# A change to a kernel

A Trainium2 kernel in raw Bass. Each change is traced through the code before it is run; then its result is given, and at the end why.

## The inputs

From the reference program:

~~~python
D_MODEL = 1024
BATCH = 1
SEQ = 256
DEPTH = 1
MIX_WIDTH = D_MODEL
FNET_WIDTH = MIX_WIDTH // 2
FNET_GROUPS = 4
FNET_GROUP_DIM = FNET_WIDTH // FNET_GROUPS
HEAD_DIM = 64
N_Q_HEADS = (MIX_WIDTH - FNET_WIDTH) // HEAD_DIM
N_KV_HEADS = 2
GQA_GROUP = N_Q_HEADS // N_KV_HEADS
ATTN_WIDTH = N_Q_HEADS * HEAD_DIM
KV_WIDTH = N_KV_HEADS * HEAD_DIM
IN_WIDTH = FNET_WIDTH + ATTN_WIDTH + 2 * KV_WIDTH
D_FF = 2752
GRID_W = 64
AXIS_DIM = HEAD_DIM // 2
ROPE_THETA = 10000.0
Q_BLOCK = 128
EPS = 1e-6
DEPTH_2 = 2
N_A = DEPTH_2 // 2
N_B = DEPTH_2 - N_A
CONV_W = 3
N_HEADS = 8
HEAD_DIM_2 = D_MODEL // N_HEADS
BLOCK = 256
TOPK = 3
Q_CHUNK = 32
ROT_DIM = HEAD_DIM_2 // 4
ROPE_THETA_2 = 500000.0
MEM_LEN = 256
MEM_HEADS = 4
MEM_HEAD_DIM = D_MODEL // MEM_HEADS
D_FF_2 = ((8 * D_MODEL + 3 * 256 - 1) // (3 * 256)) * 256
_drawn_inputs = setup_inputs
def setup_inputs(seed=0):
    out = dict(first_inputs(seed))
    for name, value in second_inputs(seed + 1).items():
        if name != "x":
            out[name + "_2"] = value
    return out
def setup_inputs(seed=0):
    import zlib
    import numpy as np
    out = dict(_drawn_inputs(seed))
    spreads = {}
    factors = {'fnet_b': 2.73,
     'q_norm': 8.0,
     'k_norm': 8.0,
     'norm_mem_2': 8.0,
     'norm_memkv_2': 8.0,
     'norm_ffn_2': 3.566,
     'norm_final_2': 2.799,
     'kv_norm_2': 8.0}
    for name, (base, spread) in spreads.items():
        noise = np.random.default_rng([zlib.crc32(name.encode()), seed]).standard_normal(out[name].shape)
        drawn = base * np.exp(spread * noise) if base else spread * noise
        out[name] = __import__('jax').numpy.asarray(drawn.astype(out[name].dtype))
    for name, factor in factors.items():
        out[name] = (out[name] * factor).astype(out[name].dtype)
    return out
~~~

## The kernel

This version passes the check below. Parts that the changes do not touch are left out, as marked.

~~~python
from contextlib import ExitStack
import numpy as np
import concourse.bass as bass
from concourse import mybir
F32 = mybir.dt.float32
F32R = mybir.dt.float32r
I32 = mybir.dt.int32
ALU = mybir.AluOpType
ACT = mybir.ActivationFunctionType
AX = mybir.AxisListType
P = 128
S = 256
D = 1024
KB = D // P
KP = KB // 2
NT = S // P
TILE = 16
RING = 3
FF = 22
LAST = 2752 % P
EPS = 1e-6
GQ_DIM, MEM_DIM, MOBA_DIM = 64, 256, 128
GQ_HEADS = 10
MEM0 = [("v", 0), ("q", 0), ("q", 1), ("q", 2), ("q", 3), ("v", 1), ("v", 2), ("v", 3)]
MOBA = [("k", 0), ("k", 1), ("v", 0), ("q", 0), ("q", 1), ("k", 2), ("q", 2), ("v", 1), ("k", 3), ("q", 3), ("v", 2), ("v", 3),
# ... lines 26 to 28 left out
PARTS = {"gqa": GQA, "mem0": MEM0, "moba": MOBA, "mem1": MEM1}
# ... lines 30 to 57 left out
PAIR, ROT, EMPTIED = {}, {}, {}
_r, _emptied = 0, {}
for _name, _pairs in PAIRS:
    if _name not in ADD:
        ROT[_name] = _r
    for _j, _p in enumerate(_pairs):
# ... lines 64 to 67 left out
        else:
            _r += 1
            _emptied[_p] = ("drained", _r)
AHEAD = {"gqa": 1, "mem0": 4, "moba": 5, "mem1": 3}
PIECES = {
    "gqa": {0: ([(1, 0, 3)], [(1, 3, 6)]), 1: ([], [(1, 6, 8), (2, 0, 1)]), 2: ([], [(2, 1, 4)]), 3: ([], [(2, 4, 7)]),
# ... lines 74 to 76 left out
    "moba": {0: ([(5, 0, 8)], [(6, 0, 8)]), 1: ([], [(7, 0, 8)]), 2: ([], [(8, 0, 8)]), 3: ([], [(9, 0, 8), (10, 0, 6)]),
             4: ([], [(10, 6, 8), (11, 0, 5)]), 5: ([], [(11, 5, 8), (12, 0, 5)]), 6: ([], [(12, 5, 8), (13, 0, 4)]),
             7: ([], [(13, 4, 8)])},
# ... lines 80 to 86 stand in the diff
           ("fnet_b", 4), ("q_norm", 1), ("k_norm", 1)]
CONSTS = [("head_ones", 2), ("ident", P), ("axial_cos", S), ("axial_sin", S), ("causal", P), ("inv_freq", 1)]
# ... lines 89 to 97 left out
FCOL, NF = columns(FOURIER)
SUMS = ["x0", "mem", "mix", "ffn2", "mix0", "mem0", "ffn0", "mix1", "mem1", "ffn1", "final"]
# ... lines 100 to 105 stand in the diff
UNITS = {"gqa": 8, "mem0": 4, "moba": 8, "mem1": 4}
UNIT0 = {"gqa": 0, "mem0": 8, "moba": 12, "mem1": 20}
SCALE = {"gqa": GQ_DIM ** -0.5, "mem0": MEM_DIM ** -0.5, "moba": MOBA_DIM ** -0.5, "mem1": MEM_DIM ** -0.5}
# ... lines 109 to 114 left out
HALVES_SWAPPED = [(i + 16) % 32 for i in range(32)]
# ... lines 116 to 118 left out
def program(nc, weights, x_t, mem_t, vectors, consts, fourier, fnet_w, positions, out_t):
    ctx = ExitStack()
    with ctx:
        def sb(name, shape, dt=F32):
            return ctx.enter_context(nc.sbuf_tensor(name, shape, dt))
        def sem(name):
            return ctx.enter_context(nc.semaphore(name))
# ... lines 126 to 128 left out
        work = sb("work", [P, KB, S])
# ... lines 130 to 132 left out
        q_t = sb("q_t", [P, KB, S])
        k_t = sb("k_t", [P, KB, S])
# ... lines 135 to 140 left out
        m_cos = sb("m_cos", [32, S])
        m_sin = sb("m_sin", [32, S])
        pos = m_cos[:].bitcast(I32)
        r_x = sb("r_x", [P, S])
        r_m = sb("r_m", [P, S])
        r_1 = sb("r_1", [P, S])
        r_2 = sb("r_2", [P, S])
        diag = sb("diag", [P, NT, P])
        scratch = sb("scratch", [P, 8, S])
        rest_s = [sb(f"rest{i}", [P, 2, S]) for i in range(3)]
        small = sb("small", [P, 2, 4, NT])
        root = sb("root", [P, 3, 2 * GQ_HEADS])
# ... lines 153 to 158 stand in the diff
        probs_t = [scratch[:, 4 + 2 * i:6 + 2 * i, :] for i in range(2)]
        conv_s = [scratch[:, 0:2, :], scratch[:, 2:4, :]]
        tap_s = scratch[:, 4:6, :]
        mem = k_t[:]
        gv_t, gk_t, f_w = q_t[:, 4, :], q_t[:, 5, :], q_t[:, 6:8, :].rearrange("p a (b d) -> p (a b) d", d=P)
# ... lines 164 to 166 left out
        bank = ctx.enter_context(nc.psum_tensor("bank", [P, 8, 2 * S], F32))
        acc = [bank[:, 4 + i, :].rearrange("p (a s) -> p a s", a=2) for i in range(4)]
        stat = acc[3]
# ... lines 170 to 180 left out
        def both(t, n=2, rows=P):
            return t.rearrange("p (o s) -> p o s", o=1).to_broadcast([rows, n, S])
        def rows_of(tile, k0, k1):
            return tile.rearrange("p (m k) c -> p m k c", m=2)[:, :, k0:k1, :]
        def pair(b):
            return slice(2 * b, 2 * b + 2)
        landed = [sem(f"weights_landed{i}") for i in range(RING)]
        start_landed = [sem(f"start_landed{i}") for i in range(KP + 2 * (RING - 1))]
        start_hi, start_lo = sem("start_hi"), sem("start_lo")
        x_landed = [sem(f"x_landed{b}") for b in range(KP)]
        vec_landed, mem_landed, const_landed = sem("vec_landed"), sem("mem_landed"), sem("const_landed")
        fourier_landed = sem("fourier_landed")
        ones_set, pads_set = sem("ones_set"), sem("pads_set")
        weight_hi, weight_lo = sem("weight_hi"), sem("weight_lo")
        tile_done = sem("tile_done")
        rest_copied, drained = sem("rest_copied"), sem("drained")
        acc_done = sem("acc_done")
        gated, whole, h_rounded, h_split = sem("gated"), sem("whole"), sem("h_rounded"), sem("h_split")
        added = sem("added")
        rounded, split_done = sem("rounded"), sem("split_done")
        squared, folded, summed = sem("squared"), sem("folded"), sem("summed")
        factor, spread, spread_taken = sem("factor"), sem("spread"), sem("spread_taken")
        linked = sem("linked")
        trig_ready, trig_done = sem("trig_ready"), sem("trig_done")
        qk_squared, qk_sum, qk_root, qk_spread, qk_normed, qk_done = (
            sem(n) for n in ("qk_squared", "qk_sum", "qk_root", "qk_spread", "qk_normed", "qk_done"))
        v_turned, v_copied = sem("v_turned"), sem("v_copied")
        f_feat, f_feat_copied, f_seq, f_seq_copied, f_out, f_rounded, f_split = (
            sem(n) for n in ("f_feat", "f_feat_copied", "f_seq", "f_seq_copied", "f_out", "f_rounded", "f_split"))
        a_scores, a_max, a_exp, a_probs, a_turned, a_turned_copied, a_out, a_rounded, a_split = (
            sem(n) for n in ("a_scores", "a_max", "a_exp", "a_probs", "a_turned", "a_turned_copied", "a_out",
                             "a_rounded", "a_split"))
# ... lines 213 to 220 stand in the diff
        FOURIER_DMAS = 4 * 16
        def landings(t):
# ... lines 223 to 227 left out
        def plan(kind):
            units = []
            for n in range(UNITS[kind]):
                if kind == "gqa":
                    b, half = GQ_UNITS[n]
                    rows = slice(half * GQ_DIM, (half + 1) * GQ_DIM)
                    units.append(dict(q=[q_t[rows, b, :]], k=[gk_t[rows, :]], v=[v_s[:, :, 0:P]],
                                      rows=rows, blocks=(4 + b, 5 + b), causal=False))
                elif kind == "moba":
                    units.append(dict(q=[q_t[:, n, :]], k=[k_t[:, n, :]], v=[v_s[:, :, n * P:(n + 1) * P]],
                                      rows=slice(0, P), blocks=(n, n + 1), causal=True, v_tile=MOBA.index(("v", n // 2))))
                else:
                    parts = PARTS[kind]
                    units.append(dict(q=[q_t[:, 2 * n + i, :] for i in range(2)],
                                      k=[k_t[:, 2 * n + i, :] for i in range(2)],
                                      v=[v_s[:, :, (2 * n + i) * P:(2 * n + i + 1) * P] for i in range(2)],
                                      rows=slice(0, P), blocks=(2 * n, 2 * n + 2), causal=False,
# ... lines 245 to 252 stand in the diff
        @block.sync
        def _(sp):
            for b in range(KP):
                sp.dma_start(rows_of(raw[0][:], 2 * b, 2 * b + 2), rows_of(weights[0], 2 * b, 2 * b + 2)).then_inc(start_landed[b], 16)
                sp.dma_start(x[:, pair(b), :], x_t[:, pair(b), :]).then_inc(x_landed[b], 16)
# ... lines 258 to 276 left out
            sp.dma_start(mem, mem_t).then_inc(mem_landed, 16)
# ... lines 278 to 288 left out
            sp.wait_ge(a_scores, UNIT0["mem0"] + UNITS["mem0"])
            sp.dma_start(mem, mem_t).then_inc(mem_landed, 16)
            tiles(FIRST["gu2"] + 4, FIRST["down2"])
            down_tiles(2)
            tiles(FIRST["moba"], FIRST["down3"])
            down_tiles(3)
            for b in range(KP):
                sp.wait_ge(out_ready, b + 1)
                sp.dma_start(out_t[:, pair(b), :], work[:, pair(b), :]).then_inc(stored, 16)
            sp.wait_ge(stored, 16 * KP)
        @block.gpsimd
        def _(pool):
# ... lines 301 to 315 stand in the diff
                    for k in (2 * p, 2 * p + 1):
                        pool.tensor_scalar(x[:, k, :], x[:, k, :], v("final_norm", k), None, ALU.mult).then_inc(x_scaled, 1)
                    pool.wait_ge(x_scaled, 3 * p + 2)
                    pool.tensor_tensor(x[:, pair(p), :], x[:, pair(p), :], both(r_1[:]), ALU.mult).then_inc(x_scaled, 1)
                    pool.wait_ge(tap_whole, 2 * (p + 1))
                    pool.tensor_tensor(tap_s, tap_s, both(r_x[:]), ALU.mult).then_inc(tap_scaled, 1)
            for i, name in enumerate(FOLDED):
                for b in (1, 2):
                    pool.wait_ge(squared, KP * SUM[name] + b + 1)
                    if b > 1:
                        pool.wait_ge(folded, 2 * i + 1)
# ... lines 327 to 334 stand in the diff
                return pe.matmul(out, hi, a.rearrange("p a s -> p (a s)"), start=first, stop=False, skip_group_check=True)
            def with_rest(out, lo, a, last):
                return pe.matmul(out[:, S:2 * S], lo, a[:, 0, :], start=False, stop=last, skip_group_check=True)
            def square_tile(t, out, a, ready=None, beside={}, in_parts=False, ks=(0, KB), ms=2, cuts=()):
# ... lines 339 to 384 left out
            def sums(name, ks=None):
                pe.wait_ge(ones_set, 2)
                if SUM[name]:
                    pe.wait_ge(spread_taken, SUM[name])
                cols = 2 if name == "mix0" else 1
                at = acc[0] if name == "final" else stat
                blocks = [0, 1, 6, 7] if name in FOLD else list(range(KB))
                if name in FOLD:
                    pe.wait_ge(folded, 2 * (FOLD[name] + 1))
                for k in blocks[slice(*ks) if ks else slice(None)]:
                    if name not in FOLD and k % 2 == 0 or k == 6:
                        pe.wait_ge(squared, KP * SUM[name] + k // 2 + 1)
                    for n in range(NT):
                        mm = pe.matmul(at[:, 0, cols * n:cols * (n + 1)], work[:, k, n * P:(n + 1) * P],
                                       weigh[:, k, 0:cols], start=k == 0 and n == 0, stop=k == KB - 1, skip_group_check=True)
                if not ks or ks[1] == len(blocks):
                    mm.then_inc(summed, 1)
            def spread_diagonal(count, half, at=stat):
                pe.wait_ge(factor, count)
                for t in range(NT):
# ... lines 405 to 414 stand in the diff
                t0 = FIRST[phase]
                for j in range(FF):
# ... lines 417 to 421 left out
                    elif in_parts:
                        ready = lambda k: {0: [(start_lo, KP - 1 + j)], KB // 2: [(weight_lo, j + 1)]}.get(k, [])
                    square_tile(t0 + j, banks_for(phase, j), xn, ready=ready, in_parts=in_parts,
                                beside=norm(name, n == 0).get(j, {}), ms=1 if j == FF - 1 and n < 2 else 2,
                                cuts=((2, 4, 6) if j == 0 else (4,)) if in_parts else (6,) if j == 0 else ())
            def down(n_ffn, norm_name, beside={}):
# ... lines 428 to 443 left out
                def pass_begins(d):
                    if d:
                        pe.wait_ge(spread_taken, SUM[norm_name] + 1)
# ... lines 447 to 472 left out
            def part(kind, j, ks=(0, KB), **more):
                what = PARTS[kind][j][0]
# ... lines 475 to 480 left out
                    value_tile(t, out, src, ks=ks, beside=more.get("beside", {}))
                else:
                    square_tile(t, out, src, ks=ks, **more)
            def attention(kind):
                u0, units = UNIT0[kind], plan(kind)
                def pieces(n, i):
                    for j, k0, k1 in PIECES[kind].get(n, ([], []))[i]:
                        part(kind, j, ks=(k0, k1))
                def scores(*ns):
                    for n in ns:
                        u, a = u0 + n, units[n]
                        if u >= 2:
                            pe.wait_ge(a_exp, u - 1)
# ... lines 494 to 504 stand in the diff
                        keys = (t + 1) * P if units[ns[0]]["causal"] else S
                        for i in range(len(units[ns[0]]["q"])):
                            for n in ns:
                                a = units[n]
                                mm = pe.matmul(acc[(u0 + n) % 2][:, t, 0:keys], a["q"][i][:, t * P:(t + 1) * P],
                                               a["k"][i][:, 0:keys], start=i == 0, stop=i == len(a["q"]) - 1)
                    mm.then_inc(a_scores, len(ns))
                for j in range(AHEAD[kind]):
                    if PAIR[kind, j] == C:
                        pe.wait_ge(drained, ROT[kind] + j + 1)
                paired = kind == "gqa"
# ... lines 516 to 520 left out
                for n, a in enumerate(units):
# ... lines 522 to 536 left out
                    if "v_tile" in a:
                        pe.wait_ge(drained, ROT[kind] + a["v_tile"] + 1)
# ... lines 539 to 571 left out
            def feature_sums(g):
                pe.wait_ge(drained, ROT["w_in"] + 4 + g // 2)
# ... lines 574 to 578 left out
            for j in range(5):
                square_tile(FIRST["w_in"] + j, banks_for("w_in", j), xn, ready=operand("mix") if j == 0 else None,
                            beside={**norm("mix"), 3: {5: head_sums}, 4: {4: head_factors}}.get(j, {}))
# ... lines 582 to 587 left out
            for g in range(4):
# ... lines 589 to 598 left out
                part("gqa", 0, ks=((2, 3), (3, 4), (4, 6), (6, 8))[g])
# ... lines 600 to 604 left out
                pe.matmul(acc[3][:, 1, :], f_w[:, g, :], probs_t[g % 2][:, 0, :], start=True, stop=True).then_inc(f_out, 1)
            attention("gqa")
            residual("w_out", lambda k: [(f_split, 4)] if k == 0 else [(a_split, UNIT0["gqa"] + 2 * (k - 3))] if k >= 4 else [])
            gate_up(1, "ffn2")
# ... lines 609 to 615 stand in the diff
            def memory_attention(layer):
                kind = f"mem{layer}"
                first = PARTS[kind].index(("q", 0))
                for j in range(AHEAD[kind]):
                    part(kind, j, **(dict(ready=operand(kind)) if j == first else {}), beside=norm(kind).get(j - first, {}))
                attention(kind)
                residual(f"mem_o{layer}", lambda k: [(a_split, UNIT0[kind] + k // 2 + 1)])
            memory_attention(0)
            gate_up(2, "ffn0")
            down(2, "ffn0")
            for j in range(AHEAD["moba"]):
                part("moba", j, **({0: dict(ready=operand("kv")), 3: dict(ready=operand("mix1"))}.get(j, {})),
                     beside=norm("mix1").get(j, {}))
# ... lines 629 to 636 left out
        def _(act):
# ... lines 638 to 648 left out
            def rest(name, j, col=None, factors=0):
                i, src = ROT[name] + j, pair_banks(name, j)[:, :, S:2 * S]
                act.wait_ge(tile_done, FIRST[name] + j + 1)
                if i >= 3:
                    act.wait_ge(drained, i - 2)
                if col is None:
                    act.activation(rest_s[i % 3][:], src, ACT.Copy).then_inc(rest_copied, 1)
                else:
                    act.wait_ge(factor, factors)
                    for n in range(NT):
                        e = act.activation(rest_s[i % 3][:, n, :], src[:, n, :], ACT.Copy, scale=col[:, n:n + 1])
                    e.then_inc(rest_copied, 1)
            def rest_part(kind, j):
                what = PARTS[kind][j][0]
# ... lines 663 to 671 stand in the diff
                e.then_inc(rounded, 1)
            def square_pair(b, src):
                act.activation(work[:, pair(b), :], src[:, pair(b), :], ACT.Square).then_inc(squared, 1)
            def stream_pair(b, write, gain, name):
# ... lines 676 to 678 left out
                if b == 0:
                    act.wait_ge(summed, SUM[name])
# ... lines 681 to 686 left out
            def gate_up(n):
                phase = f"gu{n}"
                t0 = FIRST[phase]
                for j in range(FF):
# ... lines 691 to 700 left out
                    act.wait_ge(drained, ROT[phase] + j + 1)
# ... lines 702 to 704 left out
                    if n == 0 and j == 3:
                        act.wait_ge(mem_landed, 16)
                        act.wait_ge(summed, SUM["mem"])
                        for b in range(KP):
                            square_pair(b, mem)
            def down(n, gain, name, at_3=None):
# ... lines 711 to 718 left out
                after(t0 + FF // 2 - 2)
                stream_pair(2, write, gain, name)
# ... lines 721 to 727 stand in the diff
                    if u >= 2:
# ... lines 729 to 734 stand in the diff
                def pieces(n, i):
                    for j in ended(kind, n, i):
# ... lines 737 to 741 left out
                for n, a in enumerate(units):
                    u = u0 + n
# ... lines 744 to 748 left out
                    if a["causal"]:
                        act.activation(probs_t[u % 2][:, 0, :], acc[2][:, 0, :], ACT.Copy)
                        act.activation(probs_t[u % 2][:, 1, P:S], acc[2][:, 1, P:S], ACT.Copy).then_inc(a_turned_copied, 1)
                    else:
                        act.activation(probs_t[u % 2], acc[2], ACT.Copy).then_inc(a_turned_copied, 1)
# ... lines 754 to 760 left out
                    act.activation(h[a["rows"], b0:b1, 0, :], acc[3][a["rows"], 0:b1 - b0, :], ACT.Copy).then_inc(a_rounded, 1)
# ... lines 762 to 782 left out
            for j in range(3):
                rest("w_in", j)
                after(FIRST["w_in"] + j)
                act.wait_ge(drained, ROT["w_in"] + j + 1)
# ... lines 787 to 799 left out
            act.activation(v_s[:, :, 0:P], acc[3][:, 0, :].rearrange("p (t d) -> p t d", t=NT), ACT.Copy).then_inc(v_copied, 1)
            for g in range(4):
# ... lines 802 to 808 left out
                act.activation(h[:, g, 0, :], acc[3][:, 1, :], ACT.Identity, bias=v("fnet_b", g)).then_inc(f_rounded, 1)
# ... lines 810 to 816 left out
            def trig():
                act.wait_ge(trig_ready, 1)
                act.activation(m_sin[:], scratch[0:32, 6, :], ACT.Sin).then_inc(trig_done, 1)
                act.activation(m_cos[:], scratch[0:32, 7, :], ACT.Sin).then_inc(trig_done, 1)
            down(1, "gain2", "mix0", trig)
            for p in range(KP):
                for m in range(2):
# ... lines 824 to 829 left out
                    act.activation(tap_s[:, m, :], z_s[:, m, 2:S + 2], ACT.Copy, scale=v("conv_w", 2 * KB + k)).then_inc(tap_begun, 1)
# ... lines 831 to 833 left out
                act.activation(h[:, pair(p), 0, :], tap_s, ACT.Copy).then_inc(y_rounded, 1)
# ... lines 835 to 871 left out
        def _(dve):
            links = [0]
            def link(e):
                links[0] += 1
                e.then_inc(linked, 1)
                dve.wait_ge(linked, links[0])
# ... lines 878 to 891 left out
            def add_pair(write, b, scale):
# ... lines 893 to 900 left out
                dve.scalar_tensor_tensor(x[:, pair(b), :], out[:, :, 0:S], scale, x[:, pair(b), :], ALU.mult, ALU.add).then_inc(added, 1)
# ... lines 902 to 911 left out
            def inverse_root(n, done=None):
# ... lines 913 to 915 left out
                for step in range(ROOT_STEPS):
                    link(dve.tensor_tensor(t, y, y, ALU.mult))
                    link(dve.scalar_tensor_tensor(t, t, -0.5, m, ALU.mult, ALU.mult))
                    e = dve.scalar_tensor_tensor(y, t, 1.5, y, ALU.add, ALU.mult)
                    if done is not None and step == ROOT_STEPS - 1:
                        e.then_inc(done, 1)
                    else:
                        link(e)
            def on_diagonal(col):
                for t in range(NT):
                    e = dve.tensor_scalar(diag[:, t, :], c("ident"), col[:, t:t + 1], None, ALU.mult)
                e.then_inc(factor, 1)
            def factors(name, col, at=stat):
# ... lines 929 to 938 stand in the diff
                i = ROT[name] + j
                dve.wait_ge(rest_copied, i + 1)
                e = dve.tensor_tensor(dst, pair_banks(name, j)[:, :, 0:S], rest_s[i % 3][:], ALU.add)
                if told is None:
                    link(e)
                else:
                    e.then_inc(told, 1)
            def scaled(name, j, dst, r):
                whole_of(name, j, dst)
                dve.tensor_tensor(dst, dst, both(r), ALU.mult).then_inc(drained, 1)
            def gate_up(n, name):
                phase = f"gu{n}"
                t0 = FIRST[phase]
                def scaled_halves(j):
# ... lines 953 to 959 left out
                    e.then_inc(drained, 1)
# ... lines 961 to 964 left out
                def rest(j, rows=P):
                    dve.wait_ge(h_rounded, FF * n + j + 1)
                    dve.tensor_tensor(h[0:rows, j, 1, :], gu_s[j % 3][0:rows, 0, :], h[0:rows, j, 0, :].bitcast(F32),
                                      ALU.subtract).then_inc(h_split, 1)
# ... lines 969 to 985 left out
            def down(n, gain, name, scale, between={}):
# ... lines 987 to 997 left out
                add_pair(write, 3, scale)
# ... lines 999 to 1002 left out
            def part(kind, j):
                what, i = PARTS[kind][j]
                of_memory = what == "m" if kind == "moba" else what != "q"
                if what == "v":
                    col, src, at = col_m if of_memory else col_x, pair_banks(kind, j), ROT[kind] + j
                    dve.wait_ge(rest_copied, at + 1)
                    for n in range(NT):
# ... lines 1010 to 1033 stand in the diff
                    dve.wait_ge(a_scores, u + 1)
                    if a["causal"]:
                        own = [acc[u % 2][:, t, t * P:(t + 1) * P] for t in range(NT)]
                        dve.tensor_tensor(own[0], own[0], c("causal"), ALU.add)
                        link(dve.tensor_tensor(own[1], own[1], c("causal"), ALU.add))
                        for t in range(NT):
                            e = dve.tensor_reduce(top[:, t:t + 1], acc[u % 2][:, t, 0:(t + 1) * P], AX.X, ALU.max)
# ... lines 1041 to 1047 stand in the diff
                    link(dve.reciprocal(small[:, u % 2, 3, :], small[:, u % 2, 2, :]))
                    for t in range(NT):
# ... lines 1050 to 1053 left out
                def rest(n):
                    u, a = u0 + n, units[n]
                    b0, b1 = a["blocks"]
                    dve.wait_ge(a_rounded, u + 1)
                    dve.tensor_tensor(h[a["rows"], b0:b1, 1, :], acc[3][a["rows"], 0:b1 - b0, :],
                                      h[a["rows"], b0:b1, 0, :].bitcast(F32), ALU.subtract).then_inc(a_split, 1)
                def pieces(n, i):
# ... lines 1061 to 1067 stand in the diff
                normalise(0)
                after(FIRST[kind] + AHEAD[kind] - 1)
                for n in range(len(units)):
                    if n:
                        rest(n - 1)
                    pieces(n, 0)
                    if n + 1 < len(units):
                        normalise(n + 1)
                    if n + 2 < len(units):
                        maxima(n + 2)
                    pieces(n, 1)
                rest(len(units) - 1)
# ... lines 1080 to 1114 left out
            def head_rope(g):
                part_t, n = head_group(g), 1 if g == 0 else 2
                partner = work[:, 4:4 + n, :]
# ... lines 1118 to 1123 left out
                dve.tensor_tensor(part_t, part_t, partner, ALU.add).then_inc(qk_done, 1)
            def group_rest(g):
                dve.wait_ge(f_rounded, g + 1)
                dve.scalar_tensor_tensor(h[:, g, 1, :], acc[3][:, 1, :], v("fnet_b", g), h[:, g, 0, :].bitcast(F32),
                                         ALU.add, ALU.subtract).then_inc(f_split, 1)
            def heads_in(j):
# ... lines 1130 to 1137 left out
                dve.tensor_tensor(gv_t, gv_t, r_x[:], ALU.mult).then_inc(drained, 1)
# ... lines 1139 to 1164 left out
            def trig():
                turn, red, quarter = scratch[0:32, 5, :], scratch[0:32, 6, :], scratch[0:32, 7, :]
# ... lines 1167 to 1171 left out
                for piece in TURN:
                    link(dve.scalar_tensor_tensor(red, turn, -piece, red, ALU.mult, ALU.add))
                link(dve.scalar_tensor_tensor(quarter, red, -1.0, red, ALU.mult, ALU.max))
                link(dve.tensor_scalar(red, red, -PI_BELOW, PI_BELOW, ALU.max, ALU.min))
                dve.tensor_scalar(quarter, quarter, -1.0, float(np.pi / 2), ALU.mult, ALU.add).then_inc(trig_ready, 1)
            down(1, "gain2", "mix0", 0.5, {1: trig})
            dve.wait_ge(summed, SUM["mix0"] + 1)
            sq = stat[:, 0, 0:2 * NT].rearrange("p (t w) -> p t w", w=2)
            link(dve.tensor_scalar(root[:, 0, 0:NT], sq[:, :, 0], 1.0 / D, EPS, ALU.mult, ALU.add))
            link(dve.tensor_scalar(root[:, 2, 0:NT], root[:, 0, 0:NT], EPS, None, ALU.mult))
            link(dve.scalar_tensor_tensor(root[:, 0, NT:2 * NT], sq[:, :, 1], 1.0 / D, root[:, 2, 0:NT], ALU.mult, ALU.add))
            inverse_root(2 * NT)
            dve.tensor_copy(col_1[:], root[:, 1, 0:NT])
# ... lines 1185 to 1191 stand in the diff
            dve.wait_ge(pads_set, 1)
            for p in range(KP):
                for m in range(2):
# ... lines 1195 to 1197 left out
                    whole_of("conv_in", j, conv_s[0], drained)
                    dve.wait_ge(drained, ROT["conv_in"] + j + 1)
                    z, tap = z_s[:, m, :], tap_s[:, m, :]
                    link(dve.tensor_tensor(z[:, 2:S + 2], conv_s[0][:, 0, :], conv_s[0][:, 1, :], ALU.mult))
                    dve.tensor_tensor(z[:, 2:S + 2], z[:, 2:S + 2], r_2[:], ALU.mult).then_inc(z_whole, 1)
                    if j:
                        after(FIRST["conv_in"] + j)
                    dve.wait_ge(tap_begun, k + 1)
# ... lines 1206 to 1212 stand in the diff
                after(FIRST["conv_in"] + j)
                dve.wait_ge(drained, ROT["conv_in"] + j + 1)
# ... lines 1215 to 1217 left out
                dve.tensor_tensor(h[:, pair(p), 1, :], tap_s, h[:, pair(p), 0, :].bitcast(F32), ALU.subtract).then_inc(y_split, 1)
            stream("conv_out", "norm_mem0", "mem0")
            after(FIRST["mem0"] - 1)
            def memory_attention(kind):
                ahead = PARTS[kind][0][0] != "q"
                if ahead:
                    part(kind, 0)
# ... lines 1225 to 1231 stand in the diff
                        after(FIRST[kind] + j)
                attention(kind)
            memory_attention("mem0")
            stream("mem_o0", "norm_ffn0", "ffn0")
            after(FIRST["gu2"] - 1)
            gate_up(2, "ffn0")
# ... lines 1238 to 1240 left out
            after(FIRST["moba"])
            factors("mix1", col_x)
            after(FIRST["moba"] + 1)
            def query_operand(b):
                rest_pair("mix1", b, x, "norm_mix1", h[:, KB:2 * KB])
# ... lines 1246 to 1263 stand in the diff
            memory_attention("mem1")
            stream("mem_o1", "norm_ffn1", "ffn1")
            after(FIRST["gu3"] - 1)
# ... lines 1267 to 1273 stand in the diff
def column_blocks(w):
    n = w.shape[1] // (2 * P)
# ... lines 1276 to 1279 left out
def gate_up_blocks(gate, up):
    whole = gate.shape[1] // P * P
    both = np.stack([a[:, :whole].reshape(D, -1, P) for a in (gate, up)], axis=2).reshape(D, 2 * whole)
    both = np.concatenate([both, gate[:, whole:], up[:, whole:]], axis=1)
    return column_blocks(np.pad(both, ((0, 0), (0, 2 * FF * P - both.shape[1]))))
# ... lines 1285 to 1288 left out
def constants():
# ... lines 1290 to 1297 left out
    sign = np.where(i % 32 < 16, -1.0, 1.0)[:, None]
# ... lines 1299 to 1341 left out
    for kind, parts in PARTS.items():
# ... lines 1343 to 1368 left out
~~~

## The check

Each version is built for the chip and then run in the instruction-level simulator with its race detector on. The run must end, and the outputs must be finite and agree with the reference within bounds. A version can fail by a data race, a semaphore race, a deadlock, NaN or inf, wrong values, a read of memory that it has not written, or a refusal by the build. The simulator fills memory that was never written with NaN and refuses most reads of bytes that still belong to an earlier tile.

## Change 1, to the kernel above

~~~diff
--- before.py
+++ after.py
@@ -80,7 +80,7 @@
     "mem1": {0: ([(3, 0, 8), (4, 0, 8), (5, 0, 2)], [(5, 2, 8), (6, 0, 8)]), 1: ([], [(7, 0, 8), (8, 0, 3)]),
              2: ([], [(8, 3, 8), (9, 0, 4)]), 3: ([(9, 4, 8)], [])},
 }
-ROPES = [("k", 0), ("k", 1), ("q", 1), ("k", 2), ("q", 2), ("k", 3), ("q", 3)]
+ROPES = [p for p in MOBA if p[0] in "qk"]
 VECTORS = [("ffn1_norm", KB), ("mix_norm", KB), ("ffn2_norm", KB), ("final_norm", KB), ("norm_mix0", KB),
            ("norm_mix1", KB), ("norm_mem0", KB), ("norm_mem1", KB), ("norm_memkv0", KB), ("norm_memkv1", KB),
            ("norm_ffn0", KB), ("norm_ffn1", KB), ("norm_final", KB), ("kv_norm", KB), ("conv_w", 3 * KB),
@@ -100,6 +100,8 @@
 SUM = {n: i for i, n in enumerate(SUMS)}
 FOLDED = [n for n in SUMS if n not in ("mix0", "final")]
 FOLD = {n: i for i, n in enumerate(FOLDED)}
+DIAGS = ["x0", "mem", "mix", "ffn2", "mix0", "mix0 first", "ffn0", "mix1", "ffn1", "final"]
+DIAG = {n: i + 1 for i, n in enumerate(DIAGS)}
 OPERANDS = ["x0", "memkv0", "mix", "ffn2", "mix0", "mem0", "ffn0", "memkv1", "kv", "mix1", "mem1", "ffn1"]
 OPERAND = {n: i for i, n in enumerate(OPERANDS)}
 GQ_UNITS = [(b, half) for b in range(4) for half in range(2)]
@@ -153,6 +155,7 @@
         col_x = sb("col_x", [P, NT])
         col_m = sb("col_m", [P, NT])
         col_1 = sb("col_1", [P, NT])
+        q_scale = sb("q_scale", [P, 2, NT])
         z_s = sb("z_s", [P, 2, S + 2])
         gu_s = [scratch[:, 2 * i:2 * i + 2, :] for i in range(3)]
         probs = [scratch[:, 2 * i:2 * i + 2, :] for i in range(2)]
@@ -213,8 +216,7 @@
         z_whole, tap_begun, tap_whole, tap_scaled = (sem(n) for n in ("z_whole", "tap_begun", "tap_whole", "tap_scaled"))
         y_whole, y_rounded, y_split = sem("y_whole"), sem("y_rounded"), sem("y_split")
         x_scaled = sem("x_scaled")
-        rope_swapped, rope_scaled, rope_done = sem("rope_swapped"), sem("rope_scaled"), sem("rope_done")
-        query_turned = sem("query_turned")
+        head_turned = sem("head_turned")
         out_gained, out_ready, stored = sem("out_gained"), sem("out_ready"), sem("stored")
         EMPTIES = {"added": added, "drained": drained}
         CONST_DMAS = 2 * 16
@@ -245,8 +247,6 @@
                                       qk_tile=max(parts.index(p) for p in (("q", n), ("k", n)) if p in parts),
                                       v_tile=parts.index(("v", n))))
             return units
-        def rope_partner(g):
-            return work[0:32, g % 2 * 2:g % 2 * 2 + 2, :]
         def ended(kind, n, i):
             return [piece[0] for piece in PIECES[kind].get(n, ([], []))[i] if piece[-1] == KB]
         block = ctx.enter_context(nc.Block())
@@ -301,15 +301,6 @@
             pool.memset(ones[:], 1.0).then_inc(ones_set, 1)
             pool.memset(weigh[:, :, 0:1], 1.0).then_inc(ones_set, 1)
             pool.memset(z_s[:, :, 0:2], 0.0).then_inc(pads_set, 1)
-            def block_rope():
-                pool.wait_ge(trig_done, 2)
-                for g, (what, j) in enumerate(ROPES):
-                    head, partner = (q_t if what == "q" else k_t)[0:32, pair(j), :], rope_partner(g)
-                    pool.wait_ge(rope_swapped, g + 1)
-                    pool.tensor_tensor(head, head, both(m_cos[:], 2, 32), ALU.mult).then_inc(rope_scaled, 1)
-                    pool.tensor_tensor(partner, partner, both(m_sin[:], 2, 32), ALU.mult).then_inc(rope_scaled, 1)
-                    pool.wait_ge(rope_scaled, 2 * g + 2)
-                    pool.tensor_tensor(head, head, partner, ALU.add).then_inc(rope_done, 1)
             def conv():
                 pool.wait_ge(spread_taken, SUM["mix0"] + 1)
                 for p in range(KP):
@@ -327,8 +318,6 @@
                     pool.tensor_tensor(work[:, 0:2, :], work[:, 0:2, :], work[:, pair(b), :], ALU.add).then_inc(folded, 1)
                 if name == "ffn2":
                     conv()
-                if name == "mix1":
-                    block_rope()
         @block.tensor
         def _(pe):
             def with_hi(out, hi, a, first):
@@ -405,10 +394,12 @@
                     mm = pe.matmul(at[:, half, t * P:(t + 1) * P], ones[:], diag[:, t, :], start=True, stop=True)
                 mm.then_inc(spread, 1)
             def spread_factor(name):
-                spread_diagonal(SUM[name] + (2 if SUM[name] > SUM["mix0"] else 1), 1, acc[0] if name == "final" else stat)
+                spread_diagonal(DIAG[name], 1, acc[0] if name == "final" else stat)
             def norm(name, start=False):
                 if start:
                     return {1: {7: lambda: sums(name)}, 2: {5: lambda: spread_factor(name)}}
+                if name not in DIAG:
+                    return {1: {1: lambda: sums(name)}}
                 return {1: {1: lambda: sums(name), 7: lambda: spread_factor(name)}}
             def gate_up(n, name):
                 phase = f"gu{n}"
@@ -494,11 +485,7 @@
                         if "qk_tile" in a:
                             pe.wait_ge(drained, ROT[kind] + a["qk_tile"] + 1)
                         if kind == "moba":
-                            if n < 2:
-                                pe.wait_ge(query_turned, 1)
-                                pe.wait_ge(rope_done, 1)
-                            else:
-                                pe.wait_ge(rope_done, ROPES.index(("q", n // 2)) + 1)
+                            pe.wait_ge(head_turned, ROPES.index(("q", n // 2)) + 1)
                         if kind == "gqa":
                             pe.wait_ge(qk_done, 2 if n < 4 else 3)
                     for t in range(NT):
@@ -609,7 +596,7 @@
             down(1, "ffn2")
             for j in range(COUNT["conv_in"]):
                 square_tile(FIRST["conv_in"] + j, banks_for("conv_in", j), xn, ready=operand("mix0") if j == 0 else None,
-                            beside={1: {5: lambda: spread_factor("mix0")}, 2: {5: lambda: spread_diagonal(SUM["mix0"] + 2, 0)}}.get(j, {}))
+                            beside={1: {5: lambda: spread_factor("mix0")}, 2: {5: lambda: spread_diagonal(DIAG["mix0 first"], 0)}}.get(j, {}))
                 if j == 0:
                     sums("mix0")
             residual("conv_out", lambda k: [(y_split, k // 2 + 1)])
@@ -663,9 +650,9 @@
                 if what != "v":
                     rest(kind, j)
                 elif kind == "moba":
-                    rest(kind, j, col_x, SUM["mix1"] + 2)
+                    rest(kind, j, col_x, DIAG["mix1"])
                 else:
-                    rest(kind, j, col_m, SUM["mem"] + 1)
+                    rest(kind, j, col_m, DIAG["mem"])
             def round_pair(b, src, gain, dst):
                 for k in range(2 * b, 2 * b + 2):
                     e = act.activation(dst[:, k, 0, :], src[:, k, :], ACT.Copy, scale=v(gain, k))
@@ -721,7 +708,7 @@
                 stream_pair(3, write, gain, name)
                 after(t0 + FF // 2 - 1)
             def attention(kind):
-                u0, units, scale = UNIT0[kind], plan(kind), SCALE[kind]
+                u0, units = UNIT0[kind], plan(kind)
                 def exponentials(n):
                     u, a = u0 + n, units[n]
                     act.wait_ge(a_max, u + 1)
@@ -729,6 +716,7 @@
                         act.wait_ge(a_turned, u - 1)
                     for t in range(NT):
                         keys = (t + 1) * P if a["causal"] else S
+                        scale = SCALE[kind] if kind == "gqa" else q_scale[:, 0, t:t + 1]
                         e = act.activation(probs[u % 2][:, t, 0:keys], acc[u % 2][:, t, 0:keys], ACT.Exp, scale=scale,
                                            bias=small[:, u % 2, 1, t:t + 1], accum_out=small[:, u % 2, 2, t:t + 1])
                     e.then_inc(a_exp, 1)
@@ -929,10 +917,14 @@
                 dve.wait_ge(summed, SUM[name] + 1)
                 link(dve.tensor_scalar(root[:, 0, 0:NT], at[:, 0, 0:NT], 1.0 / D, EPS, ALU.mult, ALU.add))
                 inverse_root(NT)
-                link(dve.tensor_copy(col[:], root[:, 1, 0:NT]))
-                on_diagonal(col)
+                if name in DIAG:
+                    link(dve.tensor_copy(col[:], root[:, 1, 0:NT]))
+                    on_diagonal(col)
+                else:
+                    dve.tensor_copy(col[:], root[:, 1, 0:NT]).then_inc(spread_taken, 1)
+                    dve.wait_ge(spread_taken, SUM[name] + 1)
             def spread_to(name, r):
-                dve.wait_ge(spread, SUM[name] + (2 if SUM[name] > SUM["mix0"] else 1))
+                dve.wait_ge(spread, DIAG[name])
                 dve.tensor_copy(r[:], stat[:, 1, :]).then_inc(spread_taken, 1)
                 dve.wait_ge(spread_taken, SUM[name] + 1)
             def whole_of(name, j, dst, told=None):
@@ -1010,24 +1002,25 @@
                         e = dve.scalar_tensor_tensor(v_s[:, n, 2 * P * i:2 * P * (i + 1)], src[:, n, 0:S], col[:, n:n + 1],
                                                      rest_s[at % 3][:, n, :], ALU.mult, ALU.add)
                     e.then_inc(drained, 1)
+                elif what == "q":
+                    whole_of(kind, j, q_t[:, pair(i), :], drained)
                 else:
-                    scaled(kind, j, (q_t if what == "q" else k_t)[:, pair(i), :], (r_m if of_memory else r_x)[:])
-            def swap_halves(what, j):
-                g, part_t = ROPES.index((what, j)), k_t if what == "k" else q_t
-                if g >= 2:
-                    dve.wait_ge(rope_done, g - 1)
+                    scaled(kind, j, k_t[:, pair(i), :], (r_m if of_memory else r_x)[:])
+            def query_factors(kind):
+                for i, sign in enumerate((1.0, -1.0)):
+                    e = dve.tensor_scalar(q_scale[:, i, :], col_x[:], sign * SCALE[kind], None, ALU.mult)
+                link(e)
+            def turn(what, j):
+                head, partner = (q_t if what == "q" else k_t)[0:32, pair(j), :], work[0:32, 4:6, :]
                 dve.wait_ge(drained, ROT["moba"] + MOBA.index((what, j)) + 1)
-                dve.stream_shuffle(rope_partner(g), part_t[0:32, pair(j), :], HALVES_SWAPPED).then_inc(rope_swapped, 1)
-            def turn_query():
-                head, partner = q_t[0:32, pair(0), :], work[0:32, 4:6, :]
-                dve.wait_ge(trig_done, 2)
-                dve.wait_ge(drained, ROT["moba"] + MOBA.index(("q", 0)) + 1)
+                if ROPES.index((what, j)):
+                    dve.wait_ge(head_turned, ROPES.index((what, j)))
                 link(dve.stream_shuffle(partner, head, HALVES_SWAPPED))
                 dve.tensor_tensor(head, head, both(m_cos[:], 2, 32), ALU.mult)
                 link(dve.tensor_tensor(partner, partner, both(m_sin[:], 2, 32), ALU.mult))
-                dve.tensor_tensor(head, head, partner, ALU.add).then_inc(query_turned, 1)
+                dve.tensor_tensor(head, head, partner, ALU.add).then_inc(head_turned, 1)
             def attention(kind):
-                u0, units, scale = UNIT0[kind], plan(kind), SCALE[kind]
+                u0, units = UNIT0[kind], plan(kind)
                 def maxima(n):
                     u, a = u0 + n, units[n]
                     top, low = small[:, u % 2, 0, :], small[:, u % 2, 1, :]
@@ -1041,7 +1034,10 @@
                         link(e)
                     else:
                         link(dve.tensor_reduce(top, acc[u % 2], AX.X, ALU.max))
-                    dve.tensor_scalar(low, top, -scale, None, ALU.mult).then_inc(a_max, 1)
+                    if kind == "gqa":
+                        dve.tensor_scalar(low, top, -SCALE[kind], None, ALU.mult).then_inc(a_max, 1)
+                    else:
+                        dve.tensor_tensor(low, top, q_scale[:, 1, :], ALU.mult).then_inc(a_max, 1)
                 def normalise(n):
                     u, a = u0 + n, units[n]
                     dve.wait_ge(a_exp, u + 1)
@@ -1061,7 +1057,7 @@
                     for j in ended(kind, n, i):
                         part(kind, j)
                         if kind == "moba" and MOBA[j] in ROPES:
-                            swap_halves(*MOBA[j])
+                            turn(*MOBA[j])
                         after(FIRST[kind] + j)
                 maxima(0)
                 maxima(1)
@@ -1185,7 +1181,7 @@
             link(dve.tensor_copy(col_x[:], root[:, 1, NT:2 * NT]))
             on_diagonal(col_x)
             after(FIRST["conv_in"])
-            dve.wait_ge(spread, SUM["mix0"] + 1)
+            dve.wait_ge(spread, DIAG["mix0"])
             link(dve.tensor_copy(r_x[:], stat[:, 1, :]))
             on_diagonal(col_1)
             link(dve.tensor_tensor(r_2[:], r_x[:], r_x[:], ALU.mult))
@@ -1206,7 +1202,7 @@
                     link(dve.scalar_tensor_tensor(tap, z[:, 1:S + 1], v("conv_w", KB + k), tap, ALU.mult, ALU.add))
                     dve.scalar_tensor_tensor(tap, z[:, 0:S], v("conv_w", k), tap, ALU.mult, ALU.add).then_inc(tap_whole, 1)
                 if p == 0:
-                    dve.wait_ge(spread, SUM["mix0"] + 2)
+                    dve.wait_ge(spread, DIAG["mix0 first"])
                     dve.tensor_copy(r_1[:], stat[:, 0, :]).then_inc(spread_taken, 1)
                 j = 3 * p + 2
                 whole_of("conv_in", j, conv_s[1], drained)
@@ -1225,7 +1221,7 @@
                 after(FIRST[kind])
                 factors(kind, col_x)
                 after(FIRST[kind] + 1)
-                spread_to(kind, r_x)
+                query_factors(kind)
                 for j in range(int(ahead), AHEAD[kind]):
                     part(kind, j)
                     if 1 < j < AHEAD[kind] - 1:
@@ -1246,18 +1242,20 @@
             query_operand(0)
             spread_to("mix1", r_x)
             part("moba", 0)
-            swap_halves("k", 0)
+            query_factors("moba")
             for b in range(1, KP):
                 query_operand(b)
+            dve.wait_ge(trig_done, 2)
             part("moba", 1)
-            swap_halves("k", 1)
+            turn("k", 0)
             after(FIRST["moba"] + 2)
             part("moba", 2)
+            turn("k", 1)
             part("moba", 3)
-            turn_query()
+            turn("q", 0)
             after(FIRST["moba"] + 3)
             part("moba", 4)
-            swap_halves("q", 1)
+            turn("q", 1)
             attention("moba")
             stream("moba_o", "norm_mem1", "mem1")
             after(FIRST["mem1"] - 1)
@@ -1267,7 +1265,7 @@
             gate_up(3, "ffn1")
             down(3, None, "final", 1.0)
             factors("final", col_x, acc[0])
-            dve.wait_ge(spread, SUM["final"] + 2)
+            dve.wait_ge(spread, DIAG["final"])
             dve.wait_ge(out_gained, 1)
             for b in range(KP):
                 dve.tensor_tensor(work[:, pair(b), :], q_t[:, pair(b), :], both(acc[0][:, 1, :]), ALU.mult).then_inc(out_ready, 1)
~~~

### Trace

1. Hunks in order.
 - `ROPES` is derived from `MOBA`.
 - `DIAGS`/`DIAG` number the diagonals, without mem0 and mem1.
 - `q_scale` [P,2,NT] is added, 16 bytes per partition.
 - Four rope semaphores become `head_turned`; `rope_partner` and Pool's `block_rope` go.
 - PE: `spread_factor` uses `DIAG`, `norm` skips the spread for names outside it, moba scores wait on `head_turned`, and the conv_in spread uses `DIAG`.
 - ACT: `rest_part` counts use `DIAG`; Exp takes its scale from `q_scale` except for gqa.
 - DVE: `factors`, `spread_to`, `part`, `query_factors`, `turn`, `maxima`, `pieces`, the mix0 waits, `memory_attention`, the moba prologue and the final wait.

2. `factor` and `spread` counts. Each `on_diagonal` adds one to `factor`, each `spread_diagonal` one to `spread`. The order is x0 1, mem 2, mix 3, ffn2 4, mix0 5 (`on_diagonal(col_x)`), "mix0 first" 6 (`on_diagonal(col_1)`). mem0 now adds none, so ffn0 is 7 and mix1 8; mem1 adds none, so ffn1 is 9 and final 10. `DIAG` is index plus one: the same ten values. The old formula gave ffn0 8, mix1 9, ffn1 11, final 12, which is the new count plus the one or two removed diagonals. ACT's `rest(kind, j, col_x, DIAG["mix1"])` waits for 8, and `DIAG["mem"]` is 2, as before. Uses of these counts inside left-out lines cannot be seen.

3. `diag` reuse. `on_diagonal` for ffn0 overwrites what the "mix0 first" spread read. DVE waited `spread >= DIAG["mix0 first"]` before the `r_1` copy, so that matmul was complete. For mix1 the preceding diagonal is ffn0; no printed line reads `spread` for it except through `spread_to`, whose ffn0 call lies in left-out lines. The numbering itself stays sound.

4. `spread_taken`. `sums` waits `spread_taken >= SUM[name]`. For mem0, SUM is 5, reached by the `r_1` copy. Could ffn0 (SUM 6) wait forever, now that `spread_to("mem0")` is gone? `factors` now does `dve.tensor_copy(col[:], root[:, 1, 0:NT]).then_inc(spread_taken, 1)` and waits SUM+1 = 6, so ffn0 starts. For mem1 (SUM 8) the count becomes 9 = SUM["ffn1"]. All the increments shown are DVE's, so no count can be met by a rival.

5. Bank 7, `stat`. Without the spread, what keeps PE's next write to `acc[3]` behind DVE's read of the mem0 sums? DVE waits `summed`, reads `stat` in a linked `tensor_scalar`, and only later reaches `maxima`, which increments `a_max`. ACT's Exp waits `a_max`; normalisation, turning and the output matmul into `acc[3]` follow from it. The ordering is carried by that chain. A concurrent access to that bank by another engine is not introduced.

6. Query arithmetic. `matmul(acc[...][:, t, 0:keys], a["q"][i][:, t*P:...], a["k"]...)` puts query t*P+p on partition p. Column `col_x[p, t]` is that query's inverse rms, so `q_scale[:, 0, t:t+1]` = col·SCALE is the right row factor. Row 1 is its negative; `low = top * q_scale[:, 1, :]` gives the bias, and the factor is positive, so the maximum stays a maximum. RoPE is linear, so a per-token scale moves past it. Keys still take `r_x` (moba) or `r_m`; values still take their columns. The causal constant is now multiplied by col as well; its value is in left-out lines. A usual very large negative stays negligible after the factor, while a small one could leak. This is the one numeric uncertainty.

7. `q_scale` legality and lifetime. ScalarE accepts a [P,1] pointer scale beside a pointer bias, as the Trainium skill's ScalarE page says. DVE's `tensor_tensor` has both SBUF inputs from partition 0, so the quadrant hang does not arise. First write is `query_factors`, before any mem0 `maxima`. Its first loop trip is not itself linked; the skill's VectorE page warns of stale same-engine reads when no wait or instruction lies between. Here the second `tensor_scalar` is linked after the first, and ACT reads only behind a later `a_max`. Overwrites for moba and mem1 follow `normalise`, which waited `a_exp` through the last unit.

8. `col_x` in mem0 and mem1. The copy is followed by a wait on its own increment, so `query_factors` reads fresh data. ACT's moba value rests read `col_x`; DVE waited `rest_copied` for each of them before `factors("mem1", col_x)`. That overwrite is ordered.

9. `part` for "q". `whole_of(..., drained)` adds one to `drained` as `scaled` did. In mem kinds PE waits `drained >= ROT + qk_tile + 1`. ACT's wait on `drained`, before it reuses a `rest_s` slot, sees the same count. Then `q_t` is overwritten sooner than before: `rest_copied` depends on `tile_done` of that tile, issued by PE after the earlier attention's reads, and matmuls complete in program order by the TensorE page. No reader is overtaken.

10. `ROPES` by hand. The printed `MOBA` gives k0, k1, q0, q1, k2, q2, k3, q3 at 0 to 7; any later entries are beyond the cut line. Indices 5, 6, 8, 9 of `MOBA` are k2, q2, k3, q3. The prologue turns k0, k1, q0, q1; `pieces` ends 5 and 6 at n=0, 8 at n=2, 9 at n=3. So `head_turned` rises in `ROPES` order. PE waits 3 for units 0 and 1, 4 for 2 and 3, 6 for 4 and 5, 8 for 6 and 7; each covers its key too.

11. Deadlock. DVE at n=2 runs `maxima(4)`, needing count 6, reached at n=0. At n=4 `maxima(6)` needs 8, reached at n=3. At n=0 `maxima(2)` needs 4, reached in the prologue. `turn` waits only on DVE's own `drained`, `head_turned` and `linked`. `trig_done` comes from ACT during `down(1)`. No cycle appears.

12. Inside `turn`. The first `stream_shuffle` writes `work[0:32, 4:6, :]`. Earlier readers: Pool's fold of pair(2), before `folded`, before the mix1 sums and `summed`, which `factors("mix1")` awaited. The next turn waits `head_turned` for the prior add before overwriting partner. Shuffle is linked before head is multiplied in place. The head multiply has no own wait, but the partner multiply after it is linked, and one intervening DVE op also removes staleness by the skill. The last add is ordered. The squares of mem1 into `work` come after DVE's `added`, long after.

13. Pool. With `block_rope` gone Pool proceeds to the mem1 fold, which waits `squared` first. The waits of the removed block named only removed semaphores; the printed waits have all been replaced.

14. Weighing. No printed line yields a fault. The riskiest new access is the shared partner in `work[0:32, 4:6, :]`, closed by `dve.wait_ge(head_turned, ROPES.index((what, j)))`. Next is the bank 7 read of mem0 sums, closed by the `a_max` chain. Residual risk lies in left-out counts and the mask magnitude. The forecast is a pass.

Verdict before the run: it passes the check (chance of passing: 88 in 100).

### Result

The version passed the check. It also gave the right result on a Trainium2 chip.

## Why change 1 passed

A near version deadlocked:

~~~text
DeadlockException: Deadlock detected!
simulate(): machine quiescent with 18 timeline(s) still parked — deadlock:
  core 0 I-11718: parked on SemWait { wait: SyncWait { sync_type: semaphore, id: 138, ant_name: Some("summed"), wait_mode: sem_ge_imm, wait_value: Some(7), wait_reg: None }, receive_overhead_ns: 7 }
  core 0 I-316: parked on SemWait { wait: SyncWait { sync_type: semaphore, id: 124, ant_name: Some("weight_lo"), wait_mode: sem_ge_imm, wait_value: Some(111), wait_reg: None }, receive_overhead_ns: 0 }
[cut]
~~~

From that version to this one (the hunks that bear on the fault; 5 others are left out):

~~~diff
--- before.py
+++ after.py
@@ -101,4 +101,6 @@
 FOLDED = [n for n in SUMS if n not in ("mix0", "final")]
 FOLD = {n: i for i, n in enumerate(FOLDED)}
+DIAGS = ["x0", "mem", "mix", "ffn2", "mix0", "mix0 first", "ffn0", "mix1", "ffn1", "final"]
+DIAG = {n: i + 1 for i, n in enumerate(DIAGS)}
 OPERANDS = ["x0", "memkv0", "mix", "ffn2", "mix0", "mem0", "ffn0", "memkv1", "kv", "mix1", "mem1", "ffn1"]
 OPERAND = {n: i for i, n in enumerate(OPERANDS)}
@@ -393,8 +395,10 @@
                 mm.then_inc(spread, 1)
             def spread_factor(name):
-                spread_diagonal(SUM[name] + (2 if SUM[name] > SUM["mix0"] else 1), 1, acc[0] if name == "final" else stat)
+                spread_diagonal(DIAG[name], 1, acc[0] if name == "final" else stat)
             def norm(name, start=False):
                 if start:
                     return {1: {7: lambda: sums(name)}, 2: {5: lambda: spread_factor(name)}}
+                if name not in DIAG:
+                    return {1: {1: lambda: sums(name)}}
                 return {1: {1: lambda: sums(name), 7: lambda: spread_factor(name)}}
             def gate_up(n, name):
@@ -914,8 +918,12 @@
                 link(dve.tensor_scalar(root[:, 0, 0:NT], at[:, 0, 0:NT], 1.0 / D, EPS, ALU.mult, ALU.add))
                 inverse_root(NT)
-                link(dve.tensor_copy(col[:], root[:, 1, 0:NT]))
-                on_diagonal(col)
+                if name in DIAG:
+                    link(dve.tensor_copy(col[:], root[:, 1, 0:NT]))
+                    on_diagonal(col)
+                else:
+                    dve.tensor_copy(col[:], root[:, 1, 0:NT]).then_inc(spread_taken, 1)
+                    dve.wait_ge(spread_taken, SUM[name] + 1)
             def spread_to(name, r):
-                dve.wait_ge(spread, SUM[name] + (2 if SUM[name] > SUM["mix0"] else 1))
+                dve.wait_ge(spread, DIAG[name])
                 dve.tensor_copy(r[:], stat[:, 1, :]).then_inc(spread_taken, 1)
                 dve.wait_ge(spread_taken, SUM[name] + 1)
~~~

The riskiest spot was `spread_taken`, which PE's `sums` uses as a turnstile: `pe.wait_ge(spread_taken, SUM[name])`. Before the change, `spread_to` made one increment for mem0 and one for mem1. Now `query_factors(kind)` stands in its place and makes none. The replacement is in `factors`: for a name outside `DIAG`, `dve.tensor_copy(col[:], root[:, 1, 0:NT]).then_inc(spread_taken, 1)`.

The near version shows what this prevents. Its `factors` ends in `on_diagonal(col)` for every name and leaves `spread_taken` alone. After mix0 the count is 5, and mem0 adds nothing. `sums("ffn0")` needs `SUM["ffn0"]`, which is 6, so PE waits for ever and never makes the seventh `summed` increment. The message shows `summed` parked at 7, likely DVE's `SUM[name] + 1` for ffn0; the id is not tied to an engine. The `weight_lo` wait at 111 is likely downstream.

With mem0 and mem1 no longer making a diagonal or a spread, the `factor` and `spread` counts had to be renumbered: `DIAG` gives ffn0 7 and mix1 8, and `norm` omits the spread for mem0 and mem1. The rule comes from the code: each norm before the last must advance `spread_taken` once. The message agrees with it: `summed` never reaches 7, though the printed part does not name `spread_taken`.

The trace in hindsight. The forecast was right. Step 4 decided it: it asked whether ffn0 could wait for ever and closed that with the `then_inc(spread_taken, 1)` line; the near run hangs exactly without it.

Step 13 is false: "The waits of the removed block named only removed semaphores". The block also had `pool.wait_ge(trig_done, 2)`, and `trig_done` is kept; the replacement is `dve.wait_ge(trig_done, 2)` ahead of the first `turn`.

Step 5 assumed that nothing before the attention output writes `acc[3]`, and step 12 placed mem1's squares after `added`; both rest partly on left-out lines. The result settles, for these inputs, the causal constant of step 6 and the unseen count uses of step 2.

To carry over. When a change removes a step whose semaphore increment also serves as a turnstile for later work, find which remaining line makes that increment for each affected name, and renumber every count whose producers were removed.
